# A change to a kernel

A Trainium2 kernel in raw Bass. Each change is traced through the code before it is run; then its result is given, and at the end why.

## The inputs

From the reference program:

~~~python
D_MODEL = 1024
BATCH = 1
SEQ = 256
DEPTH = 2
PLE_DIM = 256
N_EVEN = (DEPTH + 1) // 2
N_ODD = DEPTH // 2
SSD_HEADS = 16
SSD_HEAD_DIM = 64
SSD_INNER = SSD_HEADS * SSD_HEAD_DIM
SSD_GROUPS = 2
SSD_HPG = SSD_HEADS // SSD_GROUPS
SSD_STATE = 128
SSD_CONV = 4
SSD_CHUNK = 128
SSD_XBC = SSD_INNER + 2 * SSD_GROUPS * SSD_STATE
SC_DIM = 1024
SC_CONV = 3
MIX_IN = SSD_INNER + SSD_XBC + SSD_HEADS + 3 * SC_DIM
MIX_OUT = SSD_INNER + SC_DIM
ATTN_HEADS = 16
ATTN_KV_HEADS = 4
ATTN_GROUP = ATTN_HEADS // ATTN_KV_HEADS
ATTN_HEAD_DIM = 64
WINDOW = 128
ATTN_BLOCK = 128
QKV_DIM = (ATTN_HEADS + 2 * ATTN_KV_HEADS) * ATTN_HEAD_DIM
D_FF = ((8 * D_MODEL + 3 * 256 - 1) // (3 * 256)) * 256
ALPHA = (2 * DEPTH) ** 0.25
BETA = (8 * DEPTH) ** -0.25
LN_EPS = 1e-5
RMS_EPS = 1e-5
DEPTH_2 = 1
CHUNK = 64
D_MIX = D_MODEL
HEAD_DIM = 64
D_RWKV = D_MIX // 2
D_SB = D_MIX - D_RWKV
H_RWKV = D_RWKV // HEAD_DIM
H_SB = D_SB // HEAD_DIM
DECAY_LORA = 64
ICLR_LORA = 64
VRES_LORA = 32
def setup_inputs(seed=0):
    out = dict(first_inputs(seed))
    for name, value in second_inputs(seed + 1).items():
        if name != "x":
            out[name + "_2"] = value
    for name, value in third_inputs(seed + 2).items():
        if name != "x":
            out[name + "_3"] = value
    return out
def setup_inputs(seed=0):
    import zlib
    import numpy as np
    out = dict(_drawn_inputs(seed))
    spreads = {}
    factors = {'ssd_conv_b': 6.449,
     'ssd_d': 3.119,
     'ssd_norm_w': 8.0,
     'b_qkv': 5.614,
     'attn_sinks': 8.0,
     'b_o': 3.273,
     'b_ple_gate': 6.59,
     'norm1_g_2': 5.566,
     'norm2_g_2': 18.833,
     'decay_up_2': 4.528,
     'iclr_a0_2': 7.187,
     'k_k_2': 53.048,
     'k_a_2': 3.154,
     'lnx_w_2': 64.0,
     'lnx_b_2': 64.0,
     'q_norm_g_2': 33.081,
     'k_norm_g_2': 45.304,
     'sb_out_g_2': 54.048,
     'router_b_2': 53.896,
     'exp_b1_2': 41.088,
     'exp_b2_2': 64.0,
     'b_ada_3': 4.96,
     'g_pre_3': 3.423,
     'g_post_3': 37.76,
     'g_q_lat_3': 24.439,
     'g_kv_lat_3': 16.622,
     'b_merge_3': 64.0}
    for name, (base, spread) in spreads.items():
        noise = np.random.default_rng([zlib.crc32(name.encode()), seed]).standard_normal(out[name].shape)
        drawn = base * np.exp(spread * noise) if base else spread * noise
        out[name] = jnp.asarray(drawn.astype(out[name].dtype))
    for name, factor in factors.items():
        out[name] = (out[name] * factor).astype(out[name].dtype)
    return out
~~~

## The kernel

This version passes the check below. Parts that the changes do not touch are left out, as marked.

~~~python
import numpy as np
from contextlib import ExitStack
import concourse.bass as bass
from concourse import mybir
F32 = mybir.dt.float32
I32 = mybir.dt.int32
BF16 = mybir.dt.bfloat16
U32 = mybir.dt.uint32
ALU = mybir.AluOpType
ACT = mybir.ActivationFunctionType
AX = mybir.AxisListType.X
P = 128
TOK = 256
NB = TOK // P
D = 1024
DT = D // P
# ... lines 17 to 54 left out
    at, out = 0, {}
# ... lines 56 to 110 left out
        self.sem, self.base, self.raised = sem, 0, 0
    def at(self, n):
        return self.base + n
# ... lines 114 to 118 left out
    def close(self, n):
        self.base += n
class Core:
# ... lines 122 to 129 left out
        self.ps = ctx.enter_context(nc.psum_tensor("ps", [P, 8, 512], F32))
# ... lines 131 to 142 left out
        self.rstd, self.gain = self.sb("norm_rstd", [P, TOK]), self.sb("norm_gain", [P, DT])
        small = self.sb("modulations", [P, 48 + 24])
        self.mod2, self.mod3 = small[:, 0:48], small[:, 48:72]
        self.stream, self.issued, self.used = panels_in_turn(STREAM_1), 0, 0
# ... lines 147 to 152 left out
        at, n = self.v_at[name]
        return self.vec[0:parts, at + i:at + i + 1]
    def vs(self, name):
        at, n = self.v_at[name]
        return self.vec[:, at:at + n]
    def m(self, name, i=0, w=None):
        at, n = self.m_at[name]
# ... lines 160 to 165 left out
    def link(self, which, eng):
        sig = self.chain[which]
        def link(ins):
            sig.base += 1
            ins.then_inc(sig.sem, 1)
            eng.wait_ge(sig.sem, sig.base)
        return link
# ... lines 173 to 188 left out
class NormTail:
    def __init__(self, core, out, src, gain, shift):
        self.core, self.out, self.src, self.gain, self.shift_of = core, out, src, gain, shift
        self.scaled, self.ready = core.sem_g, core.sem_h
# ... lines 193 to 202 left out
    def shift(self, act):
# ... lines 204 to 206 left out
    def wait(self, pe, k):
        pe.wait_ge(self.ready.sem, self.ready.at(k + 1))
    def close(self):
        self.scaled.close(DT)
        self.ready.close(DT)
# ... lines 212 to 237 left out
def linear(core, name, src, tiles, head=None, act_work=None, pool_work=None, source=None, sync_work=None, weave=None, banks=4, seven=None):
# ... lines 239 to 270 left out
    def wait_tile(eng, i):
        which, n = order[i]
        eng.wait_ge(evac[which].sem, evac[which].at(n))
    core.wait_tile = wait_tile
# ... lines 275 to 282 left out
    with core.block() as block:
# ... lines 284 to 338 left out
        def evacuations(eng, which):
            link = core.link(which, eng)
            woven = weave.on(which, eng)
            for i, (e, take, after) in enumerate(tiles):
# ... lines 343 to 361 left out
                if e == which:
                    if fast[q]:
                        f = fast_panels.index(last_panel[q])
                        eng.wait_ge(seven.combined.sem, seven.combined.at(f + 1))
                        part = seven.tile(f, c)
                    else:
# ... lines 368 to 371 left out
                        part = core.ps[:, bank_of[n, c], 0:TOK]
                    take(eng, part).then_inc(evac[which].sem, 1)
                    if after is not None:
                        after(eng, link, wait_tile)
# ... lines 376 to 406 left out
    core.used = mine[-1] + 1
# ... lines 408 to 414 left out
class SevenProducts:
# ... lines 416 to 421 left out
    def __init__(self, core, s, parts, signals):
        def sb(name, shape):
            return s.enter_context(core.nc.sbuf_tensor("seven_" + name, shape, F32))
        self.core, self.names, self.groups = core, tuple(parts), {}
        self.first_pair, self.moving_of, self.keepers = {}, {}, {}
        for name, (first, moving, keeper, groups) in parts.items():
            self.first_pair[name], self.moving_of[name], self.keepers[name] = first, moving, keeper
            for k0, n in groups.items():
                self.groups[name, k0] = n
        self.weights = sb("weights", [P, self.BUFFERS, 3, KG // 2, P])
# ... lines 432 to 437 stand in the diff
        return self.stage[:, n % 2, c * TOK:c * TOK + TOK]
    def wait(self, pe, product, f, name, j, k0):
        if product in self.SUMMED:
            pe.wait_ge(self.summed.sem, self.summed.at(4 * f + self.SUMMED[product]))
        if product in self.TURNED and j == self.first_pair[name]:
            pe.wait_ge(self.turned.sem, self.turned.at(4 * self.groups[name, k0] + self.TURNED[product]))
# ... lines 444 to 447 left out
        at = tile[0] * PANEL + tile[1] * P
# ... lines 449 to 451 left out
            return self.moving_of[name](product, k0, p)
        k, b = {1: (p, 0), 2: (half + p, 0), 3: (half + p, 1)}[product]
        return source(k0 + k)[:, b * P:b * P + P]
# ... lines 455 to 460 stand in the diff
        w = core.ring[:, slot, 0:kn * PANEL].rearrange("p (h k c n) -> p h k c n", h=2, c=2, n=P)
        a11, a12, a21, a22 = w[:, 0, :, 0, :], w[:, 1, :, 0, :], w[:, 0, :, 1, :], w[:, 1, :, 1, :]
        s1, s2, s4 = (self.weights[:, f % self.BUFFERS, n, 0:kn // 2, :] for n in range(3))
        pool.tensor_tensor(s1, a21, a22, ALU.add).then_inc(summed.sem, 1)
        pool.tensor_tensor(a21, a11, a21, ALU.subtract).then_inc(summed.sem, 1)
        pool.wait_ge(summed.sem, summed.at(4 * f + 1))
        pool.tensor_tensor(s2, s1, a11, ALU.subtract).then_inc(summed.sem, 1)
        pool.wait_ge(summed.sem, summed.at(4 * f + 3))
        pool.tensor_tensor(s4, a12, s2, ALU.subtract).then_inc(summed.sem, 1)
# ... lines 470 to 478 left out
    def copy_first(self, act, n, one):
        if n >= 1:
            act.wait_ge(self.combined.sem, self.combined.at(n))
        act.activation(self.part[:, 0:P], one, ACT.Copy).then_inc(self.copied.sem, 1)
    def combine_first(self, dve, link, n, one):
        part = self.part
# ... lines 485 to 489 left out
    def combine_rest(self, dve, n, two):
        dve.tensor_tensor(self.stage[:, n % 2, 0:3 * P], self.part[:, :], two[:, 0:3 * P], ALU.add).then_inc(self.combined.sem, 1)
# ... lines 492 to 495 left out
    def close(self, panels):
        self.summed.close(4 * panels)
        self.turned.close(4 * len(self.groups))
        self.copied.close(panels)
        self.combined.close(panels)
# ... lines 501 to 509 left out
def bcast(ap, shape):
    return ap.to_broadcast(shape)
def copy_tiles(core, dst, eng="act", func=None, bias=None, scale=1.0):
# ... lines 513 to 519 left out
class Loaded:
    def __init__(self, sig):
        self.sig = sig
    def wait(self, pe, k):
        if k == 0:
            pe.wait_ge(self.sig.sem, self.sig.at(16))
# ... lines 526 to 529 left out
    def shift(self, act):
# ... lines 531 to 535 left out
    def close(self):
        pass
class RmsNorm(NormTail):
    def __init__(self, core, out, g, scale, shift):
# ... lines 540 to 542 left out
        self.squared, self.var, self.rooted, self.summed, self.inverse = core.sem_a, core.sem_b, core.sem_c, core.sem_d, core.sem_e
    def sums(self, pe):
        core = self.core
        for k in range(DT):
            pe.wait_ge(self.squared.sem, self.squared.at(k + 1))
            mm = pe.matmul(core.ps[:, 4, 0:TOK], core.m("ones"), self.out[:, k, :], start=(k == 0), stop=(k == DT - 1))
        mm.then_inc(self.summed.sem, 1)
    def squares(self, act):
        core = self.core
        core.load_table(act, ACT.Sqrt)
        for k in range(DT):
            act.activation(self.out[:, k, :], core.x[:, k, :], ACT.Square).then_inc(self.squared.sem, 1)
        act.wait_ge(self.var.sem, self.var.at(1))
        act.activation(core.rstd[:, :], core.rstd[:, :], ACT.Sqrt).then_inc(self.rooted.sem, 1)
    def root(self, dve):
        core = self.core
        dve.scalar_tensor_tensor(out=core.gain[:, :], in0=self.one_less, scalar=1.0, in1=self.g, op0=ALU.add, op1=ALU.mult)
        dve.wait_ge(self.summed.sem, self.summed.at(1))
# ... lines 561 to 564 left out
    def close(self):
        super().close()
        self.squared.close(DT)
        for sig in (self.var, self.rooted, self.summed, self.inverse):
            sig.close(1)
def ssd_layer(core, run, s):
    nc, ps = core.nc, core.ps
# ... lines 572 to 584 left out
    xd, sq, rstd = xbc, z, seg
    (dt_done, decay_done, dte_ready, conv_done, silu_done, small_turned, cols_copied, x_turned, x_taken, btok_ready, xde_ready,
     cbm_ready, state_summed, state_ready, bc_ready, seg_ready, exp_ready, w_ready, y_ready, y_taken, gated, squared,
     squares_summed, var_ready, root_ready, scaled) = core.shared[:26]
# ... lines 589 to 592 left out
    def conv(link, dve, dst, src, w, n, bias=None):
# ... lines 594 to 612 left out
    for t in range(DT):
# ... lines 614 to 616 left out
        def after(e, link, wait_tile, t=t):
# ... lines 618 to 646 left out
        link = core.link("act", act)
# ... lines 648 to 668 left out
        link(dve.scalar_tensor_tensor(out=dt[:, :], in0=dt[:, :], scalar=0.0, in1=ab[:, :], op0=ALU.max, op1=ALU.add))
        link(dve.tensor_scalar(ab[:, :], dt[:, :], acc[:, 0:1], -1.0, ALU.mult, ALU.mult))
        for c in range(NB):
            link(dve.tensor_tensor_scan(acs[:, c * P:c * P + P], core.m("ones")[0:16, :],
                                        ab[:, c * P:c * P + P], 0.0, ALU.mult, ALU.add))
# ... lines 674 to 751 left out
        for part in range(3):
# ... lines 753 to 786 left out
    def vector(dve):
        link = core.link("dve", dve)
# ... lines 789 to 803 left out
        dve.tensor_tensor(cbm[:, :, :], ps[:, 5, :].rearrange("p (a b) -> p a b", b=P),
                          bcast(core.m("tri_le").unsqueeze(1), [P, 4, P]), ALU.mult).then_inc(cbm_ready.sem, 1)
# ... lines 806 to 857 left out
        for t in range(DT):
            dve.wait_ge(gated.sem, gated.at(t + 1))
            dve.scalar_tensor_tensor(out=xd[:, t, :], in0=xd[:, t, :], scalar=core.v("ssd_norm", t),
                                     in1=rstd[:, t // 4, :], op0=ALU.mult, op1=ALU.mult).then_inc(scaled.sem, 1)
# ... lines 862 to 876 left out
    def xd_ready(pe, k):
        pe.wait_ge(scaled.sem, scaled.at(k + 1))
    def close():
        for sig, n in ((acs_split, 1), (x_loaded, 16), (dtw_loaded, 16), (vec_loaded, 16), (mat_loaded, 16), (core.sem_e, 1)):
            sig.close(n)
        for sig, n in zip(core.shared, (1, 1, 1, XBC_T, 3, 1, 1, NB, NB, 1, 1, 1, 1, 1, *(SSD_HEADS,) * 5, DT, DT, DT, 1, 1, 1, DT, 1, 1)):
            sig.close(n)
# ... lines 884 to 886 left out
class LayerNorm:
    def __init__(self, core, run, n, g, b, first, alpha, split, fill):
        self.core, self.run, self.n, self.first, self.alpha, self.fill = core, run, n, first, alpha, fill
        self.g, self.b = g, b
        names = ("csummed", "centered", "squared", "mean", "power", "offset", "var", "rooted", "inverse", "moved", "scaled", "ready",
# ... lines 892 to 902 stand in the diff
        self.wait(pe, "ready", k + 1)
    def tile(self, m):
        def take(e, p):
            x = self.core.x[:, m, :]
            if m < 6 and self.alpha != 1.0 and not self.split:
                return e.scalar_tensor_tensor(out=x, in0=x, scalar=self.alpha, in1=p, op0=ALU.mult, op1=ALU.add)
            return e.tensor_tensor(x, x, p, ALU.add)
        return ("dve", take, None)
    def keep(self, dve, j, k0, part):
        x = self.core.x[:, 2 * j:2 * j + 2, :]
        if k0 == 0 and j < 3:
            return dve.scalar_tensor_tensor(out=x, in0=x, scalar=self.alpha, in1=part, op0=ALU.mult, op1=ALU.add)
        return dve.tensor_tensor(x, x, part, ALU.add)
    def tensor(self, pe):
        core, ps, x, sq, ones = self.core, self.core.ps, self.core.x, self.run.sq, self.core.m("ones")
        yield self.first + 5
# ... lines 919 to 924 stand in the diff
        pe.matmul(ps[:, 5, 0:TOK], ones, self.run.shift[:, :], start=True, stop=False)
        self.wait(pe, "squared", 3)
        pe.matmul(ps[:, 5, 0:TOK], ones, sq[:, 6, :], start=False, stop=False)
        self.fill(pe, 1)
        core.wait_tile(pe, self.first + 7)
        pe.matmul(ps[:, 4, TOK:], ones, x[:, 7, :], start=False, stop=True).then_inc(*self.inc("mean"))
        self.wait(pe, "squared", 4)
        pe.matmul(ps[:, 5, 0:TOK], ones, sq[:, 7, :], start=False, stop=True).then_inc(*self.inc("power"))
        self.fill(pe, 4)
    def scalar(self, act):
        core, x, sq = self.core, self.core.x, self.run.sq
        yield self.first + 5
        core.load_table(act, ACT.Sqrt)
        for i in range(2):
            self.wait(act, "centered", i + 1)
            act.activation(sq[:, 3 * i:3 * i + 3, :], x[:, 3 * i:3 * i + 3, :], ACT.Square).then_inc(*self.inc("squared"))
        for t in (6, 7):
            yield self.first + t
            core.wait_tile(act, self.first + t)
            act.activation(sq[:, t, :], x[:, t, :], ACT.Square).then_inc(*self.inc("squared"))
        self.wait(act, "var", 1)
        act.activation(core.rstd[:, :], core.rstd[:, :], ACT.Sqrt, bias=self.run.eps[:, :]).then_inc(*self.inc("rooted"))
# ... lines 947 to 980 stand in the diff
        self.wait(dve, "offset", 1)
        link(dve.scalar_tensor_tensor(out=run.shift[:, :], in0=run.offset[:, :], scalar=-1.0, in1=run.offset[:, :], op0=ALU.mult,
                                      op1=ALU.mult))
        self.wait(dve, "power", 1)
        dve.scalar_tensor_tensor(out=rstd[:, :], in0=ps[:, 5, 0:TOK], scalar=1.0 / D, in1=run.shift[:, :], op0=ALU.mult,
                                 op1=ALU.add).then_inc(*self.inc("var"))
        link(dve.tensor_tensor(x[:, 0:4, :], x[:, 0:4, :], across(run.offset, 4), ALU.add))
        self.wait(dve, "rooted", 1)
        dve.reciprocal(rstd[:, :], rstd[:, :]).then_inc(*self.inc("inverse"))
        self.wait(dve, "inverse", 1)
        for k in range(DT):
            if k == 4:
                self.wait(dve, "moved", 1)
            dve.scalar_tensor_tensor(out=x[:, k, :], in0=x[:, k, :], scalar=self.g(k), in1=rstd[:, :], op0=ALU.mult,
                                     op1=ALU.mult).then_inc(*self.inc("scaled"))
    def gpsimd(self, pool):
        x = self.core.x
        yield self.first + 7
        self.wait(pool, "squared", 4)
        self.wait(pool, "offset", 1)
        pool.tensor_tensor(x[:, 4:8, :], x[:, 4:8, :], bcast(self.run.offset[:, :].unsqueeze(1), [P, 4, TOK]),
                           ALU.add).then_inc(*self.inc("moved"))
class LeadingNorm:
    def __init__(self, core, run, first):
        self.core, self.run, self.first = core, run, first
        self.squared, self.var, self.rooted, self.summed, self.inverse = core.sem_a, core.sem_b, core.sem_c, core.sem_d, core.sem_e
    def tensor(self, pe):
        core = self.core
        for m in range(DT):
            yield min(self.first + m + 1, self.first + DT - 1)
            pe.wait_ge(self.squared.sem, self.squared.at(m + 1))
            mm = pe.matmul(core.ps[:, 4, 0:TOK], core.m("ones"), self.run.sq[:, m, :], start=(m == 0), stop=(m == DT - 1))
        mm.then_inc(self.summed.sem, 1)
    def scalar(self, act):
        yield self.first - 1
        self.core.load_table(act, ACT.Sqrt)
        for m in range(DT):
            yield self.first + m
            act.wait_ge(self.run.x_added.sem, self.run.x_added.at(DT + m + 1))
            act.activation(self.run.sq[:, m, :], self.core.x[:, m, :], ACT.Square).then_inc(self.squared.sem, 1)
        act.wait_ge(self.var.sem, self.var.at(1))
        act.activation(self.core.rstd[:, :], self.core.rstd[:, :], ACT.Sqrt).then_inc(self.rooted.sem, 1)
    def vector(self, dve):
        core = self.core
        yield self.first - 1
        dve.scalar_tensor_tensor(out=core.gain[:, :], in0=core.mod2[:, 8:16], scalar=1.0, in1=core.vs("norm1"), op0=ALU.add, op1=ALU.mult)
        yield self.first + DT - 1
        dve.wait_ge(self.summed.sem, self.summed.at(1))
        dve.tensor_scalar(core.rstd[:, :], core.ps[:, 4, 0:TOK], 1.0 / D, RMS_EPS, ALU.mult, ALU.add).then_inc(self.var.sem, 1)
        dve.wait_ge(self.rooted.sem, self.rooted.at(1))
        dve.reciprocal(core.rstd[:, :], core.rstd[:, :]).then_inc(self.inverse.sem, 1)
    def close(self):
        self.squared.close(DT)
        for sig in (self.var, self.rooted, self.summed, self.inverse):
            sig.close(1)
ADA_BANK = 3
class Modulations:
    def __init__(self, core, run):
        self.core, self.run = core, run
# ... lines 1040 to 1042 left out
        core = self.core
        i, w = next_panel(core, pe)
        name, j = core.stream[i][0:2]
        which = 0 if name == "ada2" else 1
# ... lines 1047 to 1054 left out
    def fill(self, pe, n):
        for _ in range(n):
            self.step(pe)
    def finish(self, n, name, out, bias, slot):
        core, ps, rows = self.core, self.core.ps, self.run.rows
        half = out.shape[-1] // 2
        def vector(dve):
            yield slot
            dve.wait_ge(core.panel_used.sem, core.panel_used.at(self.last[name] + 1))
            dve.tensor_copy(rows[:, :], ps[:, ADA_BANK, 0:PANEL]).then_inc(self.rows_ready.sem, 1)
            yield slot + 2
            dve.wait_ge(self.folded.sem, self.folded.at(n + 1))
            for c in range(2):
                dve.tensor_tensor(out[:, c::2], ps[:, ADA_BANK, PANEL + c * 32:PANEL + c * 32 + half], bias[:, c::2], ALU.add)
# ... lines 1069 to 1076 left out
class PairedAttention:
# ... lines 1078 to 1080 left out
        self.core, self.prob, self.pt, self.st, self.mask = core, prob, pt, st, mask
        names = ("scored", "largest", "shifted", "exped", "summed_up", "inverted", "normed", "turned", "copied", "weighed", "stored")
        self.sem = dict(zip(names, signals))
    def wait(self, eng, name, n):
        eng.wait_ge(self.sem[name].sem, self.sem[name].at(n))
    def inc(self, name):
        return self.sem[name].sem, 1
    def close(self, pairs):
        for name, sig in self.sem.items():
            sig.close(2 * pairs if name in ("scored", "largest") else pairs)
    def scores(self, pe, p):
        ps, S, W = self.core.ps, self.SCORE_AT, self.W
# ... lines 1093 to 1105 left out
        ps, ident = self.core.ps, self.core.m("ident")
# ... lines 1107 to 1115 left out
        ps, pt, T, W = self.core.ps, self.pt, self.TURN_AT, self.W
# ... lines 1117 to 1124 left out
    def shift(self, dve, p):
# ... lines 1126 to 1143 left out
    def normalise(self, dve, p):
# ... lines 1145 to 1151 left out
        for b, (lo, hi) in enumerate(self.SPANS):
            part = pr[:, :, lo:hi]
# ... lines 1154 to 1175 left out
class WindowAttention(PairedAttention):
    def __init__(self, core, run):
        super().__init__(core, core.shared[42:53], run.prob, run.att_pt, run.st, "band")
        self.run = run
# ... lines 1180 to 1201 left out
    def tensor(self, pe):
        ps, fill = self.core.ps, self.run.modulations.fill
# ... lines 1204 to 1238 left out
    def vector(self, dve):
        core = self.core
        yield QKV0 + 5
        self.shift(dve, 0)
        yield QKV0 + 6
        self.shift(dve, 1)
        self.normalise(dve, 0)
        for p in range(8):
            yield min(QKV0 + 8 + p, QKV0 + 11)
            if p >= 1:
                self.store(dve, p - 1)
            if p + 2 < 8:
                self.shift(dve, p + 2)
            if p == 3:
                dve.wait_ge(core.panel_used.sem, core.panel_used.at(self.run.last_qkv + 1))
            if p >= 3:
                for m in {3: (0, 1), 4: (2, 3), 5: (4, 5), 6: (6, 7)}.get(p, ()):
                    dve.tensor_scalar(core.x[:, m, :], core.x[:, m, :], ALPHA, core.v("b_o", m), ALU.mult,
                                      ALU.add).then_inc(self.run.residual_ready.sem, 1)
            if p + 1 < 8:
                self.normalise(dve, p + 1)
        self.store(dve, 7)
        dve.wait_ge(self.run.residual_ready.sem, self.run.residual_ready.at(DT))
# ... lines 1262 to 1264 left out
        self.core, self.bias = core, bias
# ... lines 1266 to 1283 left out
    def vector(self, dve):
        E, bias, rest = N_EXPERTS, self.bias, self.rest
        yield UP0 + 10
        dve.wait_ge(self.cast.sem, self.cast.at(1))
        dve.tensor_tensor(rest[:, :], rest[:, :], bias[:, :], ALU.subtract).then_inc(self.left.sem, 1)
        yield UP0 + 18
        dve.wait_ge(self.cast.sem, self.cast.at(2))
        dve.tensor_tensor(rest[2 * E:, :], rest[2 * E:, :], bias[2 * E:, :], ALU.subtract).then_inc(self.left.sem, 1)
    def close(self):
        for sig, n in ((self.loaded, 16 * BIAS_PARTS), (self.cast, 2), (self.left, 2)):
            sig.close(n)
# ... lines 1295 to 1303 left out
        at, total = offsets(sizes)
# ... lines 1305 to 1326 left out
        self.sq, self.shift, self.offset = sb("ln_sq", [P, DT, TOK]), sb("ln_shift", [P, TOK]), sb("ln_offset", [P, TOK])
        self.eps, self.rows = sb("ln_eps", [P, 1]), sb("ada_rows", [P, PANEL])
        self.p_in = sb("ple_in", [P, DEPTH, 2, TOK])
        core.cond = sb("cond", [P, 2, DT, 63])
# ... lines 1331 to 1336 left out
        def gate(e, ps, j=j):
            return e.activation(h[:, j, :], ps, ACT.Silu)
        def up(e, ps, j=j):
# ... lines 1340 to 1343 left out
def embedding_tiles(core, run, layer, first):
# ... lines 1345 to 1347 left out
    for m in range(DT):
        def take(e, ps, m=m):
            core.wait_tile(e, first + m)
            return e.tensor_tensor(gate[:, m, :], gate[:, m, :], ps, ALU.mult)
        def after(e, link, wait_tile, m=m):
            wait_tile(e, first + DT + m)
            e.tensor_tensor(x[:, m, :], x[:, m, :], gate[:, m, :], ALU.add).then_inc(run.x_added.sem, 1)
        tiles.append(("dve", take, after))
    return tiles
def first_block(core, bias):
    nc = core.nc
    with ExitStack() as s:
        run = FirstRun(core, s)
        parts_of_bias = BiasParts(core, s, bias)
        run.modulations = mods = Modulations(core, run)
        ssd_tiles, ssd, (y_sc, xd), xd_ready, loads, ssd_close = ssd_layer(core, run, s)
        norms = [LayerNorm(core, run, n, (lambda k, l=l, g=g: core.v(g, l * DT + k)), (lambda k, l=l, b=b: core.v(b, l * DT + k)), first,
                           alpha, split, mods.fill)
# ... lines 1366 to 1371 stand in the diff
            return ("act", lambda e, p: e.activation(run.qkv[:, m, :], p, ACT.Identity, bias=core.v("b_qkv", m)), None)
        def attended(m):
            which, add, _ = norms[2].tile(m)
            def take(e, p):
# ... lines 1376 to 1378 left out
        tiles = ssd_tiles + [norms[0].tile(m) for m in range(DT)]
        tiles += ffn_tiles(core, run, UP0) + [norms[1].tile(m) for m in range(DT)] + embedding_tiles(core, run, 0, PG0)
        tiles += [qkv_tile(m) for m in qkv_bias] + [attended(m) for m in range(DT)]
        tiles += ffn_tiles(core, run, UP1) + [norms[3].tile(m) for m in range(DT)] + embedding_tiles(core, run, 1, PG1)
# ... lines 1383 to 1416 left out
                return run.ffn_h[:, k0 + p, P:TOK]
            return h_turned[:, {5: 0, 6: 1, 4: 2}[product], k0 // 2 + p, :]
        parts_fast = {}
        for n, name in enumerate(("ffn_up0", "ffn_dn0", "ffn_up1", "ffn_dn1")):
# ... lines 1421 to 1426 stand in the diff
                norm.wait(dve, "ready", DT)
                seven.turn(dve, 4 * layer, core.x[:, 0:4, :], core.x[:, 4:8, :], *(x_turned[:, i, :, :] for i in (0, 2, 1, 3)))
            return program
        def turn_h(layer, first):
# ... lines 1431 to 1443 left out
        linear(core, parts, None, tiles, head=head, act_work=more_loads, pool_work=clear, banks=3,
               source=Loaded(core.sem_f), seven=seven,
               weave=Weave((*pe_ssd, *(n.tensor for n in norms), window.tensor, modulation_rest, *(f[0] for f in finishes), leading.tensor),
                           (*act_ssd, *(n.scalar for n in norms), parts_of_bias.scalar, window.scalar, leading.scalar),
                           (*dve_ssd, *(n.vector for n in norms), *turns, parts_of_bias.vector, window.vector, *(f[1] for f in finishes), leading.vector),
                           (*pool_ssd, *(n.gpsimd for n in norms))))
        ssd_close()
# ... lines 1451 to 1457 stand in the diff
            sig.close(n)
class Mixer2:
    def __init__(self, core, s, y):
        nc = core.nc
# ... lines 1462 to 1466 left out
        at, total = offsets(sizes)
        arena = s.enter_context(nc.sbuf_tensor("mix2_arena", [P, total], F32))
        def view(name, pattern=None, first=0, length=None, **dims):
            lo = at[name][0] + first
            part = arena[:, lo:lo + (length or at[name][1] - first)]
# ... lines 1472 to 1484 left out
        self.mm = view("mm", "p (n i j t) -> p n i j t", i=2, j=2, t=C)
# ... lines 1486 to 1493 left out
        self.y_sq = view("mm", first=0, length=1024, **tiles)
# ... lines 1495 to 1497 left out
        self.sq = y
# ... lines 1499 to 1504 left out
def rwkv_programs(core, b2):
    ps = core.ps
# ... lines 1507 to 1522 left out
    sem = {n: reused[i] if i < len(reused) else core.counter("rwkv_" + n) for i, n in enumerate(names)}
    b2.rwkv_signals, b2.y_done = sem.values(), sem["y_done"]
    b2.rounds_copied = sem["copied"]
    def wait(eng, name, n):
        eng.wait_ge(sem[name].sem, sem[name].at(n))
    def inc(name):
        return sem[name].up()
# ... lines 1530 to 1540 left out
    def tensor(pe):
# ... lines 1542 to 1675 left out
        def each(b):
# ... lines 1677 to 1843 left out
    def vector(dve):
        link = core.link("dve", dve)
        both = core.m("lt64", 0, 2 * C)
        def shift(t):
# ... lines 1848 to 1859 left out
            dve.tensor_tensor(en[:, t, :], kk[:, t, :], kk[:, t, :], ALU.mult).then_inc(*inc("squared"))
# ... lines 1861 to 2018 left out
def stick_programs(core, b2):
    ps, ident = core.ps, core.m("ident")
    H, W, T4 = 8, 3 * P, 4
    q, k, v = (b2.qkv[:, 4 * i:4 * i + 4, :] for i in range(3))
    sq, lg, ln, vt, comp = b2.sq, b2.lg, b2.ln, b2.stick_vt, b2.qk_comp
# ... lines 2024 to 2030 left out
    sem = dict(zip(names, core.shared))
    b2.qk_var, opened = core.shared[len(names):len(names) + 2]
    def wait(eng, name, n):
        eng.wait_ge(sem[name].sem, sem[name].at(n))
    def inc(name):
        return sem[name].sem, 1
# ... lines 2037 to 2143 left out
        link = core.link("dve", dve)
# ... lines 2145 to 2201 left out
def mixers(core, y, scale1, shift1, halves):
    with ExitStack() as s:
        b2 = Mixer2(core, s, y)
        rwkv, stick = rwkv_programs(core, b2), stick_programs(core, b2)
        norm = NormTail(core, b2.h, core.x, lambda k: core.gain[:, k:k + 1], lambda k: shift1[:, k:k + 1])
# ... lines 2207 to 2214 left out
        for sig in b2.rwkv_signals:
            sig.settle()
        for sig, n in zip(core.shared, (2, 1, 1, 1, 1, 2, 2, 2, 8, 8, 8, 8, 8, 8, 8, 8, 8, 8, 8, 4, 1, 1, 1, 1, 1, 1, 1, 8)):
# ... lines 2218 to 2221 left out
        self.core, self.y = core, y
# ... lines 2223 to 2241 left out
        core, x = self.core, self.core.x
# ... lines 2243 to 2279 left out
        self.core, self.sq = core, sq
        self.squared, self.var, self.rooted, self.summed, self.inverse, self.kept = (
            core.sem_a, core.sem_b, core.sem_c, core.sem_d, core.sem_e, core.sem_f)
    def weights(self, dve):
        core = self.core
# ... lines 2285 to 2290 left out
        core = self.core
# ... lines 2292 to 2298 left out
        core = self.core
# ... lines 2300 to 2304 left out
        core = self.core
# ... lines 2306 to 2309 left out
    def close(self):
        self.squared.close(DT)
        self.kept.close(DT)
        for sig in (self.var, self.rooted, self.summed, self.inverse):
            sig.close(1)
class LoopChain:
    def __init__(self, sig, eng, u, per_turn):
        self.sig, self.eng, self.u, self.per_turn, self.n = sig, eng, u, per_turn, 0
# ... lines 2318 to 2323 left out
def mixture_of_experts(core, h, norm, bias, ring, rw):
    nc, ps = core.nc, core.ps
    E, S = N_EXPERTS, UNIT
    X = UNITS - E
    ident = core.m("ident")
    with ExitStack() as s:
# ... lines 2330 to 2392 left out
        def add(dve, u):
            for n, (q, i) in enumerate(((0, 0), (0, 1), (1, 0), (1, 1))):
                part = acc[:, 4 * i + 2 * q:4 * i + 2 * q + 2, :]
# ... lines 2396 to 2520 left out
                    link(dve.tensor_tensor_scan(cum[:, :], core.m("ones")[:, 0:E], more[:, :], 0.0, ALU.mult, ALU.add))
# ... lines 2522 to 2555 left out
        with core.block() as block:
# ... lines 2557 to 2587 left out
            def _(pe):
                n = pair_count(pe)
                with pe.Fori(0, n) as v:
                    for odd in range(2):
                        u = v * 2 + odd
                        def panel(j):
                            if j % 2 == 0:
                                sig = ring.loaded_at(j // 2, odd)
# ... lines 2596 to 2653 left out
            def _(dve):
# ... lines 2655 to 2680 left out
                for i, (q, half) in enumerate(((0, 0), (0, 1), (1, 0), (1, 1))):
                    first = 4 * half + 2 * q
                    part = acc[:, first:first + 2, :]
# ... lines 2684 to 2694 left out
        self.core = core
# ... lines 2696 to 2713 left out
        core = self.core
# ... lines 2715 to 2722 left out
def moe_layer(core, h, bias, ring, rw):
    mod = core.mod2
    norm = RmsNorm(core, h, core.vs("norm2"), mod[:, 32:40], mod[:, 24:32])
# ... lines 2726 to 2731 left out
    core.stream, core.issued, core.used = panels_in_turn(stream), 0, 0
    core.turn = 0
# ... lines 2734 to 2752 left out
        self.part = sb("part", [P, 2, TOK])
# ... lines 2754 to 2761 left out
def projections(core, b3):
    ps, ident = core.ps, core.m("ident")
    lat, z, mb, q, kv, merge, part, vt = b3.lat, b3.z, b3.mb, b3.q, b3.kv, b3.merge, b3.part, b3.vt
    names = ("squared", "lat_summed", "lat_var", "lat_root", "lat_inverse", "lat_scaled", "angles_done", "sines_done", "swapped", "taken",
             "roped", "keyed", "v_turned", "v_copied", "biases_ready")
    sem = dict(zip(names, core.shared))
    b3.sem = sem
    def wait(eng, name, n):
        eng.wait_ge(sem[name].sem, sem[name].at(n))
    def inc(name):
        return sem[name].sem, 1
# ... lines 2773 to 2835 left out
    def vector(dve):
        link = core.link("dve", dve)
        gate = core.mod3[:, 16:24]
        dve.tensor_scalar(b3.half_bias[:, :], core.vs("b_merge"), 0.5, None, ALU.mult)
        dve.scalar_tensor_tensor(out=b3.gg[:, :], in0=gate, scalar=0.5, in1=core.vs("g_post"), op0=ALU.mult,
                                 op1=ALU.mult).then_inc(*inc("biases_ready"))
        dve.wait_ge(core.const_loaded.sem, core.const_loaded.at(16))
        link(dve.tensor_copy(b3.pos[:, :], b3.pos_int[:, :]))
        rope_angles(dve, link, core, b3)
        dve.sem_inc(*inc("angles_done"))
        yield 5
        wait(dve, "lat_summed", 1)
        rs = b3.lat_rs
        for i, width in enumerate((2 * P, P)):
            ins = dve.tensor_scalar(rs[:, i * TOK:i * TOK + TOK], ps[:, 4, i * TOK:i * TOK + TOK], 1.0 / width, RMS_EPS, ALU.mult, ALU.add)
        ins.then_inc(*inc("lat_var"))
        yield 6
        wait(dve, "lat_root", 1)
        dve.reciprocal(rs[:, :], rs[:, :]).then_inc(*inc("lat_inverse"))
        wait(dve, "lat_inverse", 1)
        for k in range(3):
            g, i = (core.v("g_q_lat", k), 0) if k < 2 else (core.v("g_kv_lat"), 1)
            dve.scalar_tensor_tensor(out=lat[:, k, :], in0=lat[:, k, :], scalar=g, in1=rs[:, i * TOK:i * TOK + TOK], op0=ALU.mult,
                                     op1=ALU.mult).then_inc(*inc("lat_scaled"))
        for i, t in enumerate(tiles):
            yield rope_slot[i]
            if i == 0:
                wait(dve, "sines_done", 1)
            sin, cos = sine(i)
            wait(dve, "swapped", i + 1)
            dve.tensor_tensor(part[:, i % 2, :], ps[:, bank(i), 0:TOK], sin, ALU.mult).then_inc(*inc("taken"))
            link(dve.tensor_tensor(t, t, cos, ALU.mult))
            wait(dve, "taken", i + 1)
            dve.tensor_tensor(t, t, part[:, i % 2, :], ALU.add).then_inc(*inc("roped"))
# ... lines 2870 to 2875 left out
    def close():
        for name, n in zip(names, (1, 1, 1, 1, 1, 3, 1, 1, MLA_ROPES + MB_ROPES, MLA_ROPES + MB_ROPES, MLA_ROPES + MB_ROPES, DT, 4, 4, 1)):
            sem[name].close(n)
# ... lines 2879 to 2891 left out
def paired_attention(core, b3):
    ps, ident = core.ps, core.m("ident")
# ... lines 2894 to 2896 left out
    sem = dict(zip(names, core.shared[15:]))
# ... lines 2898 to 2902 left out
    def wait(eng, name, n):
        eng.wait_ge(sem[name].sem, sem[name].at(n))
    def inc(name):
        return sem[name].sem, 1
# ... lines 2907 to 2955 left out
    def vector(dve):
        def shift(p):
            pr, t = prob[:, p % 2], st[:, p % 2]
            wait(dve, "scored", 2 * p + 2)
            if p >= 2:
                wait(dve, "turned", p - 1)
            dve.scalar_tensor_tensor(out=pr, in0=ps[:, SCORE_AT:SCORE_AT + 2, 0:W], scalar=96 ** -0.5 if p < MLA else HD ** -0.5,
                                     in1=bcast(core.m("causal", 0, W).unsqueeze(1), [P, 2, W]), op0=ALU.mult,
                                     op1=ALU.add).then_inc(largest.sem, 1)
            largest.base += 1
            dve.wait_ge(largest.sem, largest.base)
            for b, (lo, hi) in enumerate(spans):
                x = dve.tensor_reduce(t[:, 0, 2 * b:2 * b + 2], pr[:, :, lo:hi], AX, ALU.max)
            x.then_inc(largest.sem, 1)
            largest.base += 1
            dve.wait_ge(largest.sem, largest.base)
            dve.tensor_scalar(t[:, 1, :], t[:, 0, :], -1.0, None, ALU.mult).then_inc(*inc("shifted"))
        def normalise(p):
            pr, t = prob[:, p % 2], st[:, p % 2]
            wait(dve, "exped", p + 1)
            dve.reciprocal(t[:, 3, :], t[:, 2, :]).then_inc(*inc("inverted"))
            wait(dve, "inverted", p + 1)
            lo, hi = spans[1]
            for e in range(2):
                x = dve.tensor_scalar(pr[:, e, lo:hi], pr[:, e, lo:hi], t[:, 3, 2 + e:3 + e], None, ALU.mult)
            x.then_inc(*inc("normed_late"))
        def store(p):
            wait(dve, "summed", p + 1)
            o, z = (t[:, p, :].rearrange("p (b n) -> p b n", n=P) for t in (b3.o, b3.z))
            dve.tensor_tensor(o, ps[:, TURN_AT:TURN_AT + 2, W:W + P], z, ALU.mult).then_inc(*inc("stored"))
        steps = sorted([(SCORE[p], 1, p, shift) for p in range(PAIRS)] + [(SCORE[p], 2, p, normalise) for p in range(PAIRS)] + [
            (WEIGH[p], 0, p, store) for p in range(PAIRS)], key=lambda x: x[:2])
        for slot, _, p, step in steps:
            yield slot
            step(p)
# ... lines 2991 to 3016 left out
    def close():
        for name in names:
            sem[name].close(2 * PAIRS if name == "scored" else PAIRS)
    b3.stored = sem["stored"]
    return tensor, scalar, vector, close
def last_norm(core, b3, first):
    ps, x = core.ps, core.x
    out, sq, rs = b3.out, b3.out_sq, core.rstd
    squared, var, root, summed, inverse, added = core.sem_a, core.sem_b, core.sem_c, core.sem_d, core.sem_e, core.sem_f
# ... lines 3026 to 3041 left out
    def vector(dve):
        yield first + DT - 1
        dve.wait_ge(summed.sem, summed.at(1))
        dve.tensor_scalar(rs[:, :], ps[:, 4, 0:TOK], 1.0 / D, RMS_EPS, ALU.mult, ALU.add).then_inc(var.sem, 1)
        dve.wait_ge(root.sem, root.at(1))
        dve.reciprocal(rs[:, :], rs[:, :]).then_inc(inverse.sem, 1)
        dve.wait_ge(inverse.sem, inverse.at(1))
        link = core.link("dve", dve)
        for half in range(2):
            part = slice(4 * half, 4 * half + 4)
            link(dve.tensor_tensor(out[:, part, :], out[:, part, :], bcast(rs[:, :].unsqueeze(1), [P, 4, TOK]), ALU.mult))
            dve.tensor_tensor(x[:, part, :], x[:, part, :], out[:, part, :], ALU.add).then_inc(added.sem, 1)
    return tensor, scalar, vector
def third_block(core):
    nc, x = core.nc, core.x
    with ExitStack() as s:
        b3 = Block3(core, s)
        lat, z, mb, q, kv, merge, o, y, out, h = b3.lat, b3.z, b3.mb, b3.q, b3.kv, b3.merge, b3.o, b3.y, b3.out, b3.h
        shift = core.mod3[:, 0:8]
        norm = NormTail(core, h, x, lambda k: core.gain[:, k:k + 1], lambda k: shift[:, k:k + 1])
# ... lines 3062 to 3070 left out
        def moba_out(m):
# ... lines 3072 to 3074 left out
            def after(e, link, wait_tile):
# ... lines 3076 to 3090 left out
        pe_work, act_work, dve_work, pool_work, close = projections(core, b3)
        def wait(eng, name, n):
            eng.wait_ge(b3.sem[name].sem, b3.sem[name].at(n))
        b3.wait = wait
# ... lines 3095 to 3111 left out
        linear(core, sources, None, tiles, source=norm, act_work=positions, banks=3,
               weave=Weave((*pe_work, pe_att, outputs, pe_last), (act_work, act_att, merge_biases, act_last),
                           (dve_work, dve_att, dve_last), (pool_work,)))
        close()
        close_att()
        for sig, n in ((core.sem_a, DT), (core.sem_b, 1), (core.sem_c, 1), (core.sem_d, 1), (core.sem_e, 1), (core.sem_f, 2), (y_ready, DT)):
# ... lines 3118 to 3227 left out
~~~

## The check

Each version is built for the chip and then run in the instruction-level simulator with its race detector on. The run must end, and the outputs must be finite and agree with the reference within bounds. A version can fail by a data race, a semaphore race, a deadlock, NaN or inf, wrong values, a read of memory that it has not written, or a refusal by the build. The simulator fills memory that was never written with NaN and refuses most reads of bytes that still belong to an earlier tile.

## Change 1, to the kernel above

~~~diff
--- before.py
+++ after.py
@@ -432,6 +432,7 @@
         self.stage, self.part = sb("stage", [P, 2, 2 * TOK]), sb("part", [P, 3 * P])
         self.second = sb("second", [P, P])
         self.summed, self.turned, self.copied, self.combined = signals
+        self.quiet = {}
     def takes(self, name, j):
         return name in self.first_pair and j >= self.first_pair[name]
     def tile(self, n, c):
@@ -455,6 +456,8 @@
     def sums(self, pool, f, i, fast_panels):
         core, summed = self.core, self.summed
         slot, kn = i % RING, core.stream[i][3]
+        if core.stream[i][0:2] in self.quiet:
+            self.quiet[core.stream[i][0:2]](pool)
         pool.wait_ge(core.panel_loaded[slot].sem, core.panel_loaded[slot].at(16 * (i // RING + 1)))
         if f >= self.BUFFERS:
             pool.wait_ge(core.panel_used.sem, core.panel_used.at(fast_panels[f - self.BUFFERS] + 1))
@@ -892,11 +895,13 @@
                  "x_added_up", "squares_added_up")
         self.sem = dict(zip(names, (*core.shared[28:40], *core.shared[61:63])))
         self.split = split
+        self.added_before = 0
         self.each = dict(csummed=1, centered=2, squared=4, mean=1, power=1, offset=1, var=1, rooted=1, inverse=1, moved=1, scaled=DT, ready=DT, x_added_up=2,
                          squares_added_up=1)
     def wait(self, eng, name, i):
         sig = self.sem[name]
-        eng.wait_ge(sig.sem, sig.at(self.n * self.each[name] + i))
+        before = self.added_before if name == "x_added_up" else self.n * self.each[name]
+        eng.wait_ge(sig.sem, sig.at(before + i))
     def inc(self, name):
         return self.sem[name].sem, 1
     def hook(self, pe, k):
@@ -919,6 +924,22 @@
         self.wait(pe, "x_added_up", 1)
         pe.matmul(ps[:, 4, 0:TOK], ones, self.run.offset[:, :], start=True, stop=True).then_inc(*self.inc("csummed"))
         yield self.first + 7
+        if self.split:
+            self.wait(pe, "centered", 2)
+            for t in range(4, 8):
+                if t == 6:
+                    self.wait(pe, "squares_added_up", 1)
+                    pe.matmul(ps[:, 5, 0:TOK], ones, self.run.shift[:, :], start=True, stop=False)
+                if t >= 6:
+                    core.wait_tile(pe, self.first + t)
+                mm = pe.matmul(ps[:, 4, TOK:], ones, x[:, t, :], start=(t == 4), stop=(t == 7))
+            mm.then_inc(*self.inc("mean"))
+            for t in (6, 7):
+                self.wait(pe, "squared", t - 3)
+                mm = pe.matmul(ps[:, 5, 0:TOK], ones, sq[:, t, :], start=False, stop=(t == 7))
+            mm.then_inc(*self.inc("power"))
+            self.fill(pe, 5)
+            return
         self.wait(pe, "x_added_up", 2)
         pe.matmul(ps[:, 4, TOK:], ones, self.run.offset[:, :], start=True, stop=False)
         self.wait(pe, "squares_added_up", 1)
@@ -947,34 +968,43 @@
         for k in range(DT):
             self.wait(act, "scaled", k + 1)
             act.activation(x[:, k, :], x[:, k, :], ACT.Identity, bias=self.b(k)).then_inc(*self.inc("ready"))
-    def vector(self, dve):
-        core, ps, x, run, rstd = self.core, self.core.ps, self.core.x, self.run, self.core.rstd
-        link = core.link("dve", dve)
-        def across(t, n):
-            return bcast(t[:, :].unsqueeze(1), [P, n, TOK])
-        for t in range(1, 5):
-            yield self.first + t
-            core.wait_tile(dve, self.first + t)
-            add = dve.tensor_tensor(run.offset[:, :], x[:, 0, :] if t == 1 else run.offset[:, :], x[:, t, :], ALU.add)
-            if t < 4:
-                link(add)
-        add.then_inc(*self.inc("x_added_up"))
-        yield self.first + 5
-        core.wait_tile(dve, self.first + 5)
-        self.wait(dve, "csummed", 1)
-        link(dve.tensor_scalar(run.shift[:, :], ps[:, 4, 0:TOK], -1.0 / (5 * P), None, ALU.mult))
-        for i in range(2):
-            part = x[:, 3 * i:3 * i + 3, :]
-            dve.tensor_tensor(part, part, across(run.shift, 3), ALU.add).then_inc(*self.inc("centered"))
-        late = x[:, 6:8, :]
-        link(dve.scalar_tensor_tensor(out=late, in0=late, scalar=self.alpha, in1=across(run.shift, 2), op0=ALU.mult, op1=ALU.add))
-        yield self.first + 6
+    def add_last(self, dve):
+        core, x, run = self.core, self.core.x, self.run
         core.wait_tile(dve, self.first + 6)
         self.wait(dve, "centered", 2)
         dve.tensor_tensor(run.offset[:, :], x[:, 5, :], x[:, 6, :], ALU.add).then_inc(*self.inc("x_added_up"))
         self.wait(dve, "squared", 2)
         dve.tensor_reduce(run.shift[:, :], run.sq[:, 0:6, :].rearrange("p t n -> p n t"), AX,
                           ALU.add).then_inc(*self.inc("squares_added_up"))
+    def vector(self, dve):
+        core, ps, x, run, rstd = self.core, self.core.ps, self.core.x, self.run, self.core.rstd
+        link = core.link("dve", dve)
+        def across(t, n):
+            return bcast(t[:, :].unsqueeze(1), [P, n, TOK])
+        summed = 4 if self.split else 5
+        for t in range(1, summed):
+            yield self.first + t
+            core.wait_tile(dve, self.first + t)
+            add = dve.tensor_tensor(run.offset[:, :], x[:, 0, :] if t == 1 else run.offset[:, :], x[:, t, :], ALU.add)
+            if t < summed - 1:
+                link(add)
+        add.then_inc(*self.inc("x_added_up"))
+        yield self.first + 5
+        core.wait_tile(dve, self.first + 5)
+        self.wait(dve, "csummed", 1)
+        link(dve.tensor_scalar(run.shift[:, :], ps[:, 4, 0:TOK], -1.0 / (summed * P), None, ALU.mult))
+        for i in range(2):
+            part = x[:, 3 * i:3 * i + 3, :]
+            dve.tensor_tensor(part, part, across(run.shift, 3), ALU.add).then_inc(*self.inc("centered"))
+        late = x[:, 6:8, :]
+        link(dve.scalar_tensor_tensor(out=late, in0=late, scalar=self.alpha, in1=across(run.shift, 2), op0=ALU.mult, op1=ALU.add))
+        if self.split:
+            self.wait(dve, "squared", 2)
+            dve.tensor_reduce(run.shift[:, :], run.sq[:, 0:6, :].rearrange("p t n -> p n t"), AX,
+                              ALU.add).then_inc(*self.inc("squares_added_up"))
+        yield self.first + 6
+        if not self.split:
+            self.add_last(dve)
         yield self.first + 7
         self.wait(dve, "mean", 1)
         dve.tensor_scalar(run.offset[:, :], ps[:, 4, TOK:], -1.0 / D, None, ALU.mult).then_inc(*self.inc("offset"))
@@ -1366,6 +1396,8 @@
                  for n, (g, b, l, first, alpha, split) in enumerate((
                      ("ln_mix_g", "ln_mix_b", 0, WOUT0, ALPHA, False), ("ln_ffn_g", "ln_ffn_b", 0, DN0, ALPHA, True),
                      ("ln_mix_g", "ln_mix_b", 1, WO0, 1.0, False), ("ln_ffn_g", "ln_ffn_b", 1, DN1, ALPHA, True)))]
+        for before, after in zip(norms, norms[1:]):
+            after.added_before = before.added_before + (1 if before.split else 2)
         window = WindowAttention(core, run)
         qkv_bias = [8, 9, 10, 11, 0, 1, 2, 3, 4, 5, 6, 7]
         def qkv_tile(m):
@@ -1421,6 +1453,8 @@
             parts_fast[name] = (1, turned_x, None, {0: 4 * (n // 2)}) if n % 2 == 0 else (
                 0, turned_h, norms[n].keep, {k0: 4 * (n // 2) + 1 + k0 // KG for k0 in range(0, FF_T, KG)})
         seven = SevenProducts(core, s, parts_fast, [core.counter("seven_" + n) for n in ("summed", "turned", "copied", "combined")])
+        for name, norm in (("ffn_up0", norms[0]), ("ffn_up1", norms[2])):
+            seven.quiet[name, 1] = lambda pool, norm=norm: norm.wait(pool, "scaled", DT)
         def turn_x(layer, first, norm):
             def program(dve):
                 yield first - 1
@@ -1451,7 +1485,7 @@
         parts_of_bias.close()
         leading.close()
         for name, sig in norms[0].sem.items():
-            sig.close(4 * norms[0].each[name])
+            sig.close(norms[3].added_before + 1 if name == "x_added_up" else 4 * norms[0].each[name])
         window.close(8)
         for sig, n in ((mods.rows_ready, 2), (mods.folded, 2), (window.v_turned, 1), (window.v_copied, 1), (run.residual_ready, DT),
                        (run.x_added, 2 * DT), (run.p_loaded, 16)):
~~~

### Trace

1. The diff, hunk by hunk.
 - `SevenProducts.__init__` gains the host dict `self.quiet`.
 - `sums` on Pool may call a stored function before the wait on `panel_loaded`.
 - `LayerNorm` gains `added_before`, and `wait` uses it as the base for `x_added_up`.
 - `tensor` gets a branch for `split`: four matmuls into `ps[:, 4, TOK:]`, three into `ps[:, 5, 0:TOK]`, then `fill(pe, 5)`.
 - `vector` sums 4 tiles instead of 5 when split, drops the second `x_added_up`, and moves the `tensor_reduce` into `run.shift` from slot first+6 to first+5. The old text becomes `add_last`, used when not split.
 - `first_block` computes `added_before`, fills `quiet` for `("ffn_up0", 1)` and `("ffn_up1", 1)`, and changes the `close` count.

2. Counts of `x_added_up`. The splits are False, True, False, True. A non-split norm raises it twice (end of loop, `add_last`), a split norm once. Values raised: 2, 1, 2, 1, so the bases are 0, 2, 3, 5. The loop gives 0, 0+2=2, 2+1=3, 3+2=5. Norm 1 waits for 3, norm 2 for 4 and 5, norm 3 for 6. The close count is 5+1=6, equal to the total raised. `squares_added_up` is still raised once per norm on both paths, so `n * 1 + 1` holds.

3. Arithmetic. Does the mean still come out? In a split norm `offset` holds x0+x1+x2+x3 (t = 1, 2, 3; `link` for t = 1, 2; the increment on t = 3). `shift` is -sum/(4·128). After centering, tiles 0 to 3 sum to zero over features, so the remaining sum is tiles 4 to 7, which is what `for t in range(4, 8)` adds, with start at 4 and stop at 7. Tiles 6 and 7 get `alpha*x + shift` from `late` before their products are added, as before. Power is the six reduced squares plus sq 6 and sq 7. Var is power/D minus offset squared. The values agree.

4. Tile 4 is no longer waited for at slot first+4. Is it complete when centered? `core.wait_tile(dve, self.first + 5)` waits on the cumulative DVE evacuation counter, and tile 4 was counted earlier on that same counter. That wait covers it.

5. PE reads of x. Tiles 4 and 5: `self.wait(pe, "centered", 2)`, and the second centering instruction writes tiles 3 to 5. The Trainium skill says Vector instructions run from a strict FIFO, but a same-engine read after write still needs a semaphore; here the reader is another engine waiting on the completing increment. Tile 6: `core.wait_tile(pe, self.first + 6)`; the evacuation comes after `late`, which is linked and so complete. Tile 7 likewise. Nothing rewrites tiles 4 to 7 before `mean`: Pool adds `offset` only after `self.wait(pool, "offset", 1)`, and DVE writes `offset` after waiting for `mean`.

6. `run.shift` is now overwritten in slot first+5. Who still reads it? The two centering instructions and `late`. `late` is linked. The centerings are covered through ACT: `squared` 2 is raised by squares that waited for `centered` 2, and DVE waits for `squared` 2 before the reduce. That wait also covers the reads of sq 0:6. Afterwards PE reads `shift` at t == 6 behind `squares_added_up` 1. DVE overwrites `shift` after `offset`, hence after `mean`; the t == 7 matmul carries `mean` and is issued after the shift matmul. The skill states that matmuls complete in program order, so the read is over.

7. `run.offset`. The csummed matmul reads it. DVE waits for `csummed` in slot 5 and next writes `offset` in slot 7 after `mean`. For the next norm, Pool's earlier read is ended by `moved`, which DVE awaited, and DVE's own read of it is linked.

8. PSUM. The group in bank 4's upper half opens with start at t = 4. The skill says this clears the bank's bits but not data; the csummed half is already finished and was read before `centered` 2. DVE and PE therefore do not meet in bank 4. The group in bank 5 opens at t = 6 in another bank, so interleaving with the open bank 4 group clears nothing of it. Its matmuls are shift (start), sq6, sq7 (stop). DVE reads bank 5 after `power`. DVE reads bank 4 after `mean`, while PE by then writes only banks 5 and 3. `squared` is awaited at t - 3 = 3 and 4, matching the four increments.

9. Fill. Previously 1 + 4 calls, now 5 in one place, with no ordinary panel taken between them, so `next_panel` hands out the same panels in the same order. Tile 7's evacuation did not need the first fill: the PE slot is first+7, where PE had already issued that tile's products.

10. Can DVE's earlier wait for `squared` 2 hang? ACT's program also yields first+5 and needs only `centered` 1 and 2, which DVE issues before its wait. ACT's copy of the next fast panel waits for `combined` of the previous one. If ACT worked on several later panels before its slot first+5, a cycle could form, but both engines run the same `evacuations` loop over tiles, with panel 3 belonging to tiles first+6 and first+7. The exact place of the weave call is left out. Since the DVE program calls `wait_tile(first+5)` in that slot, it follows tile 5's evacuation and likely precedes tile 6's.

11. `quiet`. Pool waits for `scaled` 8 of norm 0 before the sums of `("ffn_up0", 1)`. Scaling of k ≥ 4 needs `moved`, raised by Pool in its program at WOUT0+7. Would Pool reach the sums first? If so it would hang. `ffn_up0` panels follow `WOUT0` tiles, panel 0 is not fast (`first_pair` 1), and slot WOUT0+7 lies before any up tile. In stream order `moved` is issued first. Pool's main loop is left out, so a run-ahead of sums cannot be excluded from the print. Norm 2 with `ffn_up1` has the same shape: target 2·8+8=24.

12. Does anything else needed for `scaled` 8 depend on Pool's sums? DVE needs `inverse` (ACT, DVE) and `moved`. PE's mean and power need tiles of wout0 or wo0. Neither needs the sums of up panel 1. The lambda binds `norm=norm`, and `self.groups` shows one group for up, so the key matches one panel. The key `core.stream[i][0:2]` is hashable if entries are tuples; `panels_in_turn` is left out.

13. Operands. The new matmuls use fp32 SBUF operands with 256 columns within one bank, as the old ones did; the moved `tensor_reduce` is unchanged. There is no new storage.

14. Weighing. Counts, values, PSUM groups and orderings close. The riskiest new access is the earlier overwrite of `run.shift`, closed by the link on `late` (the centerings are also covered by `self.wait(dve, "squared", 2)`). The residual doubt is the order of Pool's `sums` against the `gpsimd` program, where a hang would appear; stream order speaks against it. The forecast is a pass.

Verdict before the run: it passes the check (chance of passing: 83 in 100).

### Result

The version passed the check. It also gave the right result on a Trainium2 chip.

## Why change 1 passed

A near version failed with a data race:

~~~text
RaceCondition: Single-core race (core 0)
WRITE(ln_shift) without proper synchronization with prior op READ(ln_shift) which is PE instruction #1553, but this WRITE is only synchronized with PE instructions through #1552.
Prior Instruction I-2386 :  PE Matmult wait:S[layer_signal62]>=2 out=[dt.float32@ps_set+2560:[[4096, 128], [1, 256]]] in=[dt.float32@ln_shift_set:[[256, 128], [1, 256]], dt.float32@mat_set+704:[[3414, 128], [1, 128]]] start_tensor_calc=True stop_tensor_calc=False tile_size=(128, 128) tile_position=(0, 0) 
[cut]
~~~

From that version to this one:

~~~diff
--- before.py
+++ after.py
@@ -928,10 +928,11 @@
             self.wait(pe, "centered", 2)
             for t in range(4, 8):
+                if t == 6:
+                    self.wait(pe, "squares_added_up", 1)
+                    pe.matmul(ps[:, 5, 0:TOK], ones, self.run.shift[:, :], start=True, stop=False)
                 if t >= 6:
                     core.wait_tile(pe, self.first + t)
                 mm = pe.matmul(ps[:, 4, TOK:], ones, x[:, t, :], start=(t == 4), stop=(t == 7))
             mm.then_inc(*self.inc("mean"))
-            self.wait(pe, "squares_added_up", 1)
-            pe.matmul(ps[:, 5, 0:TOK], ones, self.run.shift[:, :], start=True, stop=False)
             for t in (6, 7):
                 self.wait(pe, "squared", t - 3)
@@ -1007,6 +1008,4 @@
         yield self.first + 7
         self.wait(dve, "mean", 1)
-        if self.split:
-            self.wait(dve, "squares_added_up", 1)
         dve.tensor_scalar(run.offset[:, :], ps[:, 4, TOK:], -1.0 / D, None, ALU.mult).then_inc(*self.inc("offset"))
         self.wait(dve, "offset", 1)
~~~

The tightest place is the end of a split norm, where DVE rewrites `run.shift` in slot first+7 after waiting only for `mean` and its own `offset`. PE's last reader of that buffer is the matmul of `ones` with `self.run.shift[:, :]`. In this version it is issued at `t == 6`, ahead of the `t == 7` matmul that carries `mean`. The Trainium skill states that matmuls start and complete in program order, so `mean` also proves the shift read finished.

The near version issued that matmul after `mm.then_inc(*self.inc("mean"))`. Its message fits: the reader is PE #1553, output `ps_set+2560` (5 × 512, bank 5), waiting for `layer_signal62` at 2, the `squares_added_up` target of norm 1. The write was ordered only through #1552, the matmul carrying `mean`. The message does not name the writing instruction; it is likely the `scalar_tensor_tensor` into `run.shift`. The near version's extra DVE wait for `squares_added_up` did not help: DVE raises that count itself, before PE reads. Deciding rule: a wait covers the incrementing PE instruction and earlier ones, not a later one. The message shows it, and the skill page supplies the order.

The trace in hindsight. The forecast was right. Step 6 decided it: it saw that "the t == 7 matmul carries `mean` and is issued after the shift matmul" and used matmul completion order. Step 14 ranks the earlier reduce into `run.shift`, behind `squared` 2, as riskiest; the near run points at the later overwrite that step 6 had already closed. Steps 10, 11 and 12 rest partly on left-out code: the weave call, Pool's main loop and `panels_in_turn`. The pass settles that neither the `quiet` wait nor the earlier `squared` wait hangs there. Step 8's account of which banks PE writes while DVE reads bank 4 also leans on left-out bank code; the simulator reported no conflict and the chip result was right.

To carry over. When matmuls are reordered around the one that carries a semaphore increment, check that every PE read of a buffer the waiting engine later overwrites, after waiting on PE only for that increment, is issued no later than that matmul. A wait on a count the overwriting engine raised itself, before the read, does not order it.
